# A change to a kernel

A Trainium2 kernel in Tile. Each change is traced through the code before it is run; then its result is given, and at the end why.

## The inputs

From the reference program:

~~~python
D_MODEL = 1024
BATCH = 1
SEQ = 512
DEPTH = 2
N_A_LAYERS = DEPTH // 2
N_B_LAYERS = DEPTH - N_A_LAYERS
PLE_DIM = 256
SSM_DIM = D_MODEL
SSM_GROUP_DIM = 16
SSM_GROUPS = SSM_DIM // SSM_GROUP_DIM
SSM_STATE = 64
SSM_CHUNK = 128
N_HEADS = 8
HEAD_DIM = 64
Q_BLOCK = 128
REL_BUCKETS = 32
REL_MAX_EXACT = REL_BUCKETS // 2
REL_MAX_DIST = 128
D_FF = 2816
CONV_WIDTH = 3
NEG_INF = -1e30
EPS = 1e-6
kernel_name = "yoco_s5_diffattn_convffn_hybrid"
~~~

The reference program's inputs, by name, type and shape:

~~~text
x: float32 [1, 512, 1024]
p: float32 [2, 1, 512, 256]
ssm_norm: float32 [1, 1024]
ssm_w_in: float32 [1, 1024, 1024]
ssm_log_dt: float32 [1, 64]
ssm_lambda_re: float32 [1, 64, 64]
ssm_lambda_im: float32 [1, 64, 64]
ssm_b_re: float32 [1, 64, 64, 16]
ssm_b_im: float32 [1, 64, 64, 16]
ssm_c_re: float32 [1, 64, 16, 64]
ssm_c_im: float32 [1, 64, 16, 64]
ssm_d: float32 [1, 1024]
ssm_w_glu: float32 [1, 1024, 2048]
kv_norm: float32 [1024]
kv_w: float32 [1024, 2048]
k_norm: float32 [64]
attn_norm: float32 [1, 1024]
attn_w_q: float32 [1, 1024, 1024]
q_norm: float32 [1, 64]
lambda_q1: float32 [1, 64]
lambda_k1: float32 [1, 64]
lambda_q2: float32 [1, 64]
lambda_k2: float32 [1, 64]
subln: float32 [1, 128]
attn_w_o: float32 [1, 1024, 1024]
rel_bias: float32 [32, 8]
ffn_norm: float32 [2, 1024]
ffn_w_up: float32 [2, 1024, 5632]
ffn_conv_w: float32 [2, 3, 5632]
ffn_conv_b: float32 [2, 5632]
ffn_w_down: float32 [2, 2816, 1024]
ple_norm: float32 [2, 1024]
ple_w_gate: float32 [2, 1024, 1024]
ple_w_proj: float32 [2, 256, 1024]
~~~

## The kernel

This version passes the check below.

~~~python
import math
from contextlib import ExitStack
import numpy as np
import concourse.bass as bass
import concourse.tile as tile
from concourse import mybir
from concourse.masks import make_identity
F32 = mybir.dt.float32
F32R = mybir.dt.float32r
BF16 = mybir.dt.bfloat16
AF = mybir.ActivationFunctionType
ALU = mybir.AluOpType
AX = mybir.AxisListType
PSUM = bass.MemoryType.PSUM
P = 128
D = 1024
T = 512
NT = T // P
KD = D // P
DFF = 2816
NF = DFF // P
PLE = 256
EPS = 1e-6
NH = 8
SSM_GROUPS = 64
HD = 64
REL = 32
NEG_INF = -1e30
BANKS = {"mm": 2, "sc": 2, "aux": 2, "tp": 2}
LAM_INIT = 0.8 - 0.6 * math.exp(-0.3)
def two_pi_parts():
    a = math.floor(2 * math.pi * 2 ** 9) / 2 ** 9
    b = math.floor((2 * math.pi - a) * 2 ** 21) / 2 ** 21
    return a, b, 2 * math.pi - a - b
MAGIC = 1.5 * 2.0 ** 23
TWO_PI = two_pi_parts()
LN2 = (math.floor(math.log(2.0) * 2 ** 14) / 2 ** 14, math.log(2.0) - math.floor(math.log(2.0) * 2 ** 14) / 2 ** 14)
PI_LOW = float(np.nextafter(np.float32(math.pi), np.float32(0)))
TURN = float(np.nextafter(np.float32(2 * math.pi), np.float32(0)))
class Trunk:
    def __init__(self, ctx, tc, io):
        self.tc, self.nc, self.io = tc, tc.nc, io
        nc = self.nc
        pool = lambda name, **k: ctx.enter_context(tc.tile_pool(name=name, **k))
        self.cpool = pool("const", bufs=1)
        self.wpool = pool("weights", bufs=6)
        self.npool = pool("norm", bufs=2)
        self.psum = pool("psum", bufs=1, space=PSUM)
        self.ident = self.cpool.tile([P, P], F32, name="ident")
        make_identity(nc, self.ident)
        self.flip = self.cpool.tile([P, P], F32, name="flip")
        self.mhalf = self.cpool.tile([P, 16], F32, name="mhalf")
        nc.vector.memset(self.mhalf, -0.5)
        self.xall = self.cpool.tile([P, NT, D], F32, name="x")
        self.x = [self.xall[:, t, :] for t in range(NT)]
        self.junk = self.cpool.tile([P, D], BF16, name="junk")
        self.hTh = self.cpool.tile([P, KD, T], F32R, name="hTh")
        self.hTl = self.cpool.tile([P, KD, T], F32R, name="hTl")
        self.cw = self.cpool.tile([P, 2 * NF, 4], F32, name="cw")
        self.neglam = self.cpool.tile([P, 1], F32, name="neglam")
        self.qgain = self.cpool.tile([P, 1], F32, name="qgain")
        self.gains = self.cpool.tile([P, 4, KD], F32, name="gains")
        self.nw = self.nb = 0
        self.later = []
    def bank(self, name, tag=None):
        if tag is None:
            tag = ("mm", "sc")[self.nb % 2]
            self.nb += 1
        return self.psum.tile([P, 512], F32, tag=tag, name=name, bufs=BANKS[tag])
    def stage(self, src):
        st = self.wpool.tile([P, 1024], F32, tag="wst", name=f"wst{self.nw}", bufs=5)
        self.nw += 1
        self.nc.sync.dma_start(st, src)
        return st
    def weight(self, src, g=None):
        return self.split(self.stage(src), g)
    def split(self, st, g=None):
        nc = self.nc
        hi = self.wpool.tile([P, 1024], F32R, tag="whi", name=f"hi_{st.name}")
        lo = self.wpool.tile([P, 1024], F32R, tag="wlo", name=f"lo_{st.name}")
        if g is None:
            nc.scalar.copy(hi, st)
            nc.vector.tensor_tensor(lo, st, hi.bitcast(F32), ALU.subtract)
            return hi, lo
        for k in range(2):
            c = slice(512 * k, 512 * k + 512)
            nc.scalar.activation(hi[:, c], st[:, c], AF.Copy, scale=g[:, k:k + 1])
            nc.vector.scalar_tensor_tensor(lo[:, c], st[:, c], g[:, k:k + 1], hi[:, c].bitcast(F32),
                                           ALU.mult, ALU.subtract)
        return hi, lo
    def weights(self, src, g=None):
        return [self.weight(src[k], None if g is None else g[:, 2 * k:2 * k + 2]) for k in range(KD // 2)]
    def mm3(self, out, lhs, rhs, start, stop):
        nc = self.nc
        (ah, al), (bh, bl) = lhs, rhs
        nc.tensor.matmul(out, ah, bh, start=start, stop=False)
        nc.tensor.matmul(out, ah, bl, start=False, stop=False)
        nc.tensor.matmul(out, al, bh, start=False, stop=stop)
    def norm(self, nm):
        nc = self.nc
        g = self.npool.tile([P, D], F32, tag="gain", name=f"g_{nm}")
        nc.sync.dma_start(g, self.io[nm].broadcast_to([P, D]))
        def step(t):
            rs = self.npool.tile([P, 1], F32, tag="rs", name=f"rs_{nm}{t}", bufs=4)
            nc.gpsimd.tensor_tensor(rs, self.mean_square(t, nm), self.mhalf[:, 0:1], ALU.pow)
            xn = self.npool.tile([P, D], F32, tag="xn", name=f"xn_{nm}{t}")
            nc.vector.scalar_tensor_tensor(xn, self.x[t], rs[:, 0:1], g, ALU.mult, ALU.mult)
            for c in range(2):
                self.turn(xn, t, c, nm)
        return step
    def mean_square(self, t, nm, on_dve=False):
        nc = self.nc
        ss = self.npool.tile([P, 1], F32, tag="ss", name=f"ss_{nm}{t}", bufs=4)
        if on_dve:
            nc.vector.tensor_tensor_reduce(self.junk, self.x[t], self.x[t], 1.0, 0.0, ALU.mult, ALU.add, ss)
        else:
            nc.scalar.activation(self.junk, self.x[t], AF.Square, accum_out=ss)
        ms = self.npool.tile([P, 1], F32, tag="ms", name=f"ms_{nm}{t}", bufs=4)
        nc.vector.tensor_scalar(ms, ss, 1.0 / D, EPS, ALU.mult, ALU.add)
        return ms
    def turn(self, x, t, c, nm, tag="tp"):
        ps = self.bank(f"tp_{nm}{t}_{c}", tag)
        for j in range(4):
            k = 4 * c + j
            self.nc.tensor.transpose(ps[:, j * P:(j + 1) * P], x[:, k * P:(k + 1) * P], self.ident)
        self.split_hT(ps, 4 * c, t)
    def split_hT(self, ps, k, t):
        oh = self.hTh[:, k:k + 4, t * P:(t + 1) * P]
        ol = self.hTl[:, k:k + 4, t * P:(t + 1) * P]
        src = ps.rearrange("p (k t) -> p k t", k=4)
        self.nc.scalar.copy(oh, src)
        self.nc.vector.tensor_tensor(ol, src, oh.bitcast(F32), ALU.subtract)
    def load_conv(self, i):
        self.nc.sync.dma_start(self.cw, self.io["conv"][i])
    def ffn(self, i, nxt, order=(0, 1), before=None, after=None):
        nc, tc, io = self.nc, self.tc, self.io
        with ExitStack() as ctx:
            fp = ctx.enter_context(tc.tile_pool(name=f"ffn{i}", bufs=2))
            inter = {}
            for a, b in ((0, 12), (12, NF)):
                fs = range(a, b)
                if a == 0:
                    fs = range(2, b)
                    w = [self.up_weights(i, f) for f in range(2)]
                    ps = [self.up_banks(i, f) for f in range(2)]
                    for hf in order:
                        for f in range(2):
                            self.up(ps[f], w[f], slice(hf * 256, hf * 256 + 256))
                    for f in range(2):
                        inter[f] = self.conv_gate(i, f, fp, ps[f])
                for f in fs:
                    if a == 0 and f == b - 4 and before:
                        before()
                    w = self.up_weights(i, f)
                    ps = self.up_banks(i, f)
                    self.up(ps, w, slice(0, T))
                    inter[f] = self.conv_gate(i, f, fp, ps)
                for nb in range(2):
                    last = b == NF and nb == 1
                    n = nxt() if last else None
                    w = [self.weight(io["w_down"][i, nb, k // 2]) for k in range(a, b, 2)]
                    wk = lambda k: [p.rearrange("p (k n) -> p k n", k=2)[:, k % 2, :] for p in w[(k - a) // 2]]
                    po = [self.bank(f"dn{i}_{a}_{nb}_{t}") for t in range(NT)]
                    mid = a + 6 if last else b
                    def down(k, t):
                        self.mm3(po[t], [z[:, t * P:(t + 1) * P] for z in inter[k]], wk(k), k == a, k == b - 1)
                    for k in range(a, mid):
                        for t in range(NT):
                            down(k, t)
                    for t in range(NT):
                        for k in range(mid, b):
                            down(k, t)
                        if last and t:
                            n(t - 1)
                        self.add_x(t, nb, po[t])
                    if last:
                        n(NT - 1)
                    if a == 0 and nb == 0 and after:
                        after()
            return n
    def up_weights(self, i, f):
        return [self.weight(self.io["w_up"][i, f, c]) for c in range(2)]
    def up_banks(self, i, f):
        return [self.bank(f"up{i}_{f}_{s}") for s in range(2)]
    def up(self, ps, w, c):
        for s in range(2):
            for k in range(KD):
                wk = [z.rearrange("p (k s n) -> p k s n", k=4, s=2)[:, k % 4, s, :] for z in w[k // 4]]
                self.mm3(ps[s][:, c], wk, (self.hTh[:, k, c], self.hTl[:, k, c]), k == 0, k == KD - 1)
    def conv_gate(self, i, f, fp, ps):
        nc = self.nc
        acc = []
        for s in range(2):
            n = f + s * NF
            c = fp.tile([P, T], F32, tag=f"acc{s}", name=f"acc{i}_{f}_{s}")
            nc.scalar.activation(c, ps[s], AF.Identity, bias=self.cw[:, n, 3:4], scale=self.cw[:, n, 2:3])
            nc.vector.scalar_tensor_tensor(c[:, 1:], ps[s][:, :T - 1], self.cw[:, n, 1:2], c[:, 1:], ALU.mult, ALU.add)
            nc.vector.scalar_tensor_tensor(c[:, 2:], ps[s][:, :T - 2], self.cw[:, n, 0:1], c[:, 2:], ALU.mult, ALU.add)
            acc.append(c)
        nc.scalar.activation(acc[0], acc[0], AF.Gelu_apprx_tanh)
        nc.vector.tensor_tensor(acc[1], acc[0], acc[1], ALU.mult)
        ih = fp.tile([P, T], F32R, tag="ih", name=f"ih{i}_{f}", bufs=14)
        il = fp.tile([P, T], F32R, tag="il", name=f"il{i}_{f}", bufs=14)
        nc.scalar.copy(ih, acc[1])
        nc.vector.tensor_tensor(il, acc[1], ih.bitcast(F32), ALU.subtract)
        return ih, il
    def ple(self, i, me, nxt):
        nc, tc, io = self.nc, self.tc, self.io
        with ExitStack() as ctx:
            pp = ctx.enter_context(tc.tile_pool(name=f"ple{i}", bufs=2))
            pT = self.weight(io["pT"][i])
            pk = lambda k, t: [z.rearrange("p (k t) -> p k t", k=2)[:, k, t * P:(t + 1) * P] for z in pT]
            for nb in range(2):
                n = nxt() if nb else None
                wp = self.weight(io["w_proj"][i, nb, 0])
                wpk = lambda k: [z.rearrange("p (k n) -> p k n", k=2)[:, k, :] for z in wp]
                w = self.weights(io["w_gate"][i, nb], self.gains[:, 2 + i])
                pg = [self.bank(f"pg{i}_{nb}_{t}") for t in range(NT)]
                if nb:
                    for t in range(NT):
                        self.project_k(pg[t], w, t, 0, KD // 2)
                for t in range(NT):
                    pr = self.bank(f"pr{i}_{nb}_{t}", "aux")
                    for k in range(2):
                        self.mm3(pr, pk(k, t), wpk(k), k == 0, k == 1)
                    self.project_k(pg[t], w, t, KD // 2 if nb else 0, KD)
                    if nb and t:
                        n(t - 1)
                    s = pp.tile([P, 512], F32, tag="sg", name=f"sg{i}_{nb}_{t}")
                    nc.scalar.activation(s, pg[t], AF.Sigmoid, scale=me.rs[:, t:t + 1])
                    nc.vector.tensor_tensor(s, pr, s, ALU.mult)
                    self.add_x(t, nb, s)
            n(NT - 1)
            return n
    def ssm_load(self, sp):
        nc, io = self.nc, self.io
        xk = io["x"].rearrange("t p d -> (t p) d").rearrange("(k j) d -> k j d", j=4)
        par = sp.tile([P, 292], F32, name="s5", bufs=1)
        st = []
        for j in range(4):
            nc.sync.dma_start(self.x[j], xk[:, j, :])
            if j == 0:
                nc.sync.dma_start(par, io["s5"])
            st.append(self.stage(io["w_in"][0, j]))
        self.gssm, self.maskS, self.dskip = par[:, :8], par[:, 8:10], par[:, 10:42]
        self.lr, self.li, self.grid, self.dsrc = par[:, 42:74], par[:, 74:106], par[:, 106:130], par[:SSM_GROUPS, 130:]
        self.arena = [self.wpool.tile([P, D], F32, tag="wst", name=f"arena{n}", bufs=5) for n in range(2)]
        return st
    def ssm_dt(self, sp):
        nc, V = self.nc, self.nc.vector
        dsrc = self.dsrc
        self.halfpi = sp.tile([P, 1], F32, name="halfpi", bufs=1)
        V.memset(self.halfpi, math.pi / 2)
        V.memset(dsrc[:, 161:162], math.e)
        nc.gpsimd.tensor_tensor(dsrc[:, 160:161], dsrc[:, 161:162], dsrc[:, 160:161], ALU.pow)
        V.tensor_scalar(dsrc[:, 128:160], dsrc[:, 128:160], dsrc[:, 160:161], None, ALU.mult)
        dps = self.bank("dt", "sc")
        nc.tensor.matmul(dps[:, :32], dsrc[:, :128], dsrc[:, 128:160], start=True, stop=True)
        self.dt = self.arena[1][:, 64:96]
        V.tensor_copy(self.dt, dps[:, :32])
    def ssm_params(self, sp):
        nc, io = self.nc, self.io
        n = [0, 0]
        arena, arena2 = self.arena
        def tl(shape=None):
            if shape is None:
                n[1] += 1
                if n[1] > 32:
                    return arena2[:, 888 + 32 * (n[1] - 33):888 + 32 * (n[1] - 32)]
                return arena[:, 32 * (n[1] - 1):32 * n[1]]
            n[0] += 1
            return sp.tile(list(shape), F32, name=f"sp{n[0]}", bufs=1)
        V, A_, S_, M_ = nc.vector, ALU.add, ALU.subtract, ALU.mult
        def tt(a, b, op, o=None):
            o = tl() if o is None else o
            V.tensor_tensor(o, a, b, op)
            return o
        def ts(a, s1, op0, s2=None, op1=None, o=None):
            o = tl() if o is None else o
            if op1 is None:
                V.tensor_scalar(o, a, s1, None, op0)
            else:
                V.tensor_scalar(o, a, s1, s2, op0, op1)
            return o
        lr, li, grid = self.lr, self.li, self.grid
        halfpi, dt = self.halfpi, self.dt
        mag = self.exp(tt(lr, dt, M_), tl, sp.tile([P, 32], mybir.dt.int32, name="sp_int", bufs=1))
        th = tt(li, dt, M_)
        t = tl()
        turns = ts(th, 1.0 / (2 * math.pi), M_, MAGIC, A_, t)
        V.tensor_scalar(turns, turns, MAGIC, None, S_)
        r = th
        for cst in TWO_PI:
            o = tl()
            V.scalar_tensor_tensor(o, turns, -cst, r, M_, A_)
            r = o
        r = ts(r, PI_LOW, ALU.min, -PI_LOW, ALU.max)
        sn, cs, ab = tl(), tl(), tl()
        nc.scalar.activation(ab, r, AF.Abs)
        nc.scalar.activation(sn, r, AF.Sin)
        nc.scalar.activation(cs, ab, AF.Sin, bias=halfpi[:, 0:1], scale=-1.0)
        oc = tl((P, 2, 32, 4))
        pw = lambda i: (oc[:, 0, :, i - 1], oc[:, 1, :, i - 1])
        cm = [tl() for _ in range(4)]
        def cmul(a, b, o):
            for t, x, y in zip(cm, (a[0], a[1], a[0], a[1]), (b[0], b[1], b[1], b[0])):
                tt(x, y, M_, t)
            tt(cm[0], cm[1], S_, o[0])
            tt(cm[2], cm[3], A_, o[1])
        tt(mag, cs, M_, pw(1)[0])
        tt(mag, sn, M_, pw(1)[1])
        cmul(pw(1), pw(1), pw(2))
        cmul(pw(2), pw(1), pw(3))
        cmul(pw(2), pw(2), pw(4))
        m2 = tt(mag, mag, M_)
        self.mag4 = tt(m2, m2, M_, tl((P, 32)))
        den = tt(tt(lr, lr, M_), tt(li, li, M_), A_)
        rden = tl()
        V.reciprocal(rden, den)
        wc = tl((P, 2, 32, 4))
        f = (wc[:, 0, :, 3], wc[:, 1, :, 3])
        am1 = ts(pw(1)[0], -1.0, A_)
        ai = pw(1)[1]
        tt(tt(tt(am1, lr, M_), tt(ai, li, M_), A_), rden, M_, f[0])
        tt(tt(tt(ai, lr, M_), tt(am1, li, M_), S_), rden, M_, f[1])
        for j in range(3):
            cmul(f, pw(3 - j), (wc[:, 0, :, j], wc[:, 1, :, j]))
        self.wc, self.oc = wc, oc
        ph = ts(r, 2.0 / math.pi, M_)
        q = ts(ph, MAGIC, A_, MAGIC, S_)
        ph = tt(ph, q, S_)
        hi = tl()
        V.tensor_copy(hi.bitcast(F32R), ph)
        lo = tt(ph, hi, S_)
        fr = tl((P, 32, 24))
        big = [P, 32, 24]
        g3 = grid.rearrange("p (o n) -> p o n", o=1).broadcast_to(big)
        bc = lambda z: z.rearrange("p (n o) -> p n o", o=1).broadcast_to(big)
        V.tensor_tensor(fr, g3, bc(hi), M_)
        rn = arena2[:, 120:888].rearrange("p (q n) -> p q n", q=32)
        V.tensor_scalar(rn, fr, MAGIC, MAGIC, A_, S_)
        V.tensor_tensor(fr, fr, rn, S_)
        V.tensor_tensor(rn, g3, bc(lo), M_)
        V.tensor_tensor(fr, fr, rn, A_)
        self.frac = fr
        self.toep = [sp.tile([P, 512], F32, name=f"toep{n}", bufs=1) for n in range(2)]
        for t in self.toep:
            nc.gpsimd.memset(t, 0.0)
        self.decay = [sp.tile([P, 512], F32, name=f"decay{n}", bufs=1) for n in range(2)]
        self.first = tl((P, P))
        nc.gpsimd.memset(self.first, 1.0)
        nc.gpsimd.memset(self.first[:, 0:1], 0.0)
        self.magic = tl((P, 1))
        nc.gpsimd.memset(self.magic, MAGIC)
    def exp(self, x, tl, itile):
        V, A_, S_, M_ = self.nc.vector, ALU.add, ALU.subtract, ALU.mult
        n, r, p = tl(), tl(), tl()
        V.tensor_scalar(x, x, 88.0, -87.0, ALU.min, ALU.max)
        V.tensor_scalar(n, x, 1.0 / math.log(2.0), MAGIC, M_, A_)
        V.tensor_scalar(n, n, MAGIC, None, S_)
        V.scalar_tensor_tensor(r, n, -LN2[0], x, M_, A_)
        V.scalar_tensor_tensor(r, n, -LN2[1], r, M_, A_)
        V.tensor_scalar(p, r, 1.0 / 5040, 1.0 / 720, M_, A_)
        V.tensor_tensor(p, p, r, M_)
        for c in (1.0 / 120, 1.0 / 24, 1.0 / 6, 0.5, 1.0):
            V.scalar_tensor_tensor(p, p, c, r, A_, M_)
        V.tensor_scalar(n, n, 127.0, 2.0 ** 23, A_, M_)
        V.tensor_copy(itile, n)
        V.scalar_tensor_tensor(p, p, 1.0, itile.bitcast(F32), A_, M_)
        return p
    def ssm_tables(self, sp, b):
        nc = self.nc
        fr = self.frac[:, 4 * b:4 * b + 4, :]
        sh = [P, 4, 8, 16]
        s = sp.tile([P, 512], F32, tag="ang", name=f"ang{b}", bufs=1)
        v = s.rearrange("p (q a b) -> p q a b", q=4, a=8)
        a = fr[:, :, :8].rearrange("p q (a o) -> p q a o", o=1).broadcast_to(sh)
        c = fr[:, :, 8:].rearrange("p q (o b) -> p q o b", o=1).broadcast_to(sh)
        nc.vector.tensor_tensor(v, a, c, ALU.add)
        r = sp.tile([P, 512], F32, tag="rnd", name=f"rnd{b}", bufs=1)
        nc.scalar.activation(r, s, AF.Identity, bias=self.magic[:, 0:1])
        nc.vector.scalar_tensor_tensor(s, r, MAGIC, s, ALU.subtract, ALU.subtract)
        sn = sp.tile([P, 512], F32, tag="sin", name=f"sin{b}", bufs=2)
        cs = sp.tile([P, 512], F32, tag="cos", name=f"cos{b}", bufs=2)
        dk = self.decay[b % 2]
        for q in range(4):
            c = slice(q * P, (q + 1) * P)
            nc.scalar.activation(dk[:, c], self.first, AF.Copy, scale=self.mag4[:, 4 * b + q:4 * b + q + 1])
        nc.scalar.activation(sn, s, AF.Sin, scale=-TURN)
        nc.scalar.activation(r, s, AF.Abs)
        nc.scalar.activation(cs, r, AF.Sin, bias=self.halfpi[:, 0:1], scale=-TURN)
        return cs, sn, dk
    def cprod(self, sp, coef, mat, b, nm, conj):
        V, n = self.nc.vector, 4
        sh = [P, 4, n, 16]
        o = sp.tile([P, 2, 4, n, 16], F32, tag=f"{nm}c", name=f"{nm}c{b}", bufs=1)
        k = [coef[:, r, 4 * b:4 * b + 4, :].rearrange("p q (n o) -> p q n o", o=1).broadcast_to(sh) for r in range(2)]
        m = [mat[:, r].rearrange("p q (o c) -> p q o c", o=1).broadcast_to(sh) for r in range(2)]
        t = sp.tile([P, 4, n, 16], F32, tag=f"{nm}t", name=f"{nm}t{b}", bufs=1)
        V.tensor_tensor(o[:, 0], k[0], m[0], ALU.mult)
        V.tensor_tensor(t, k[1], m[1], ALU.mult)
        V.tensor_tensor(o[:, 0], o[:, 0], t, ALU.subtract)
        t = sp.tile([P, 4, n, 16], F32, tag=f"{nm}t", name=f"{nm}t2_{b}", bufs=1)
        V.tensor_tensor(o[:, 1], k[0], m[1], ALU.mult)
        V.tensor_tensor(t, k[1], m[0], ALU.mult)
        if conj:
            V.scalar_tensor_tensor(o[:, 1], o[:, 1], -1.0, t, ALU.mult, ALU.subtract)
        else:
            V.tensor_tensor(o[:, 1], o[:, 1], t, ALU.add)
        return o
    def pad(self, dst, src):
        for g in range(2):
            self.nc.scalar.activation(dst[:, :, :, g, :], src, AF.Copy, scale=self.maskS[:, g:g + 1])
    def ssm_coefs(self, sp, b):
        bc = sp.tile([P, 2, 2, 4, 16], F32, tag="bc", name=f"bc{b}", bufs=2)
        self.nc.sync.dma_start(bc, self.io["s5_bc"][b])
        return bc, self.cprod(sp, self.wc, bc[:, 0], b, "w", True), self.cprod(sp, self.oc, bc[:, 1], b, "o", False)
    def ssm_prep(self, sp, b, coefs):
        nc = self.nc
        bc, wc, oc = coefs
        wp = sp.tile([P, 8, 4, 2, 16], F32, tag="wp", name=f"wp{b}", bufs=1)
        self.pad(wp, wc.rearrange("p r q n c -> p (r q) n c"))
        op = sp.tile([P, 8, 5, 2, 16], F32, tag="op", name=f"op{b}", bufs=2)
        self.pad(op[:, :, 1:], oc.rearrange("p r q n c -> p (r q) n c"))
        self.pad(op[:, :, 0:1], bc[:, 1].rearrange("p r q (o c) -> p (r q) o c", o=1))
        op = op.rearrange("p (r q) n g c -> p r q (n g c)", r=2)
        wp = wp.rearrange("p (r q) n g c -> p r q (n g c)", r=2)
        ctrl = sp.tile([P, 2, 512], F32, tag="ctrl", name=f"ctrl{b}", bufs=2)
        for r in range(2):
            ps = self.bank(f"ct{b}_{r}", "tp")
            for q in range(4):
                nc.tensor.transpose(ps[:, q * P:(q + 1) * P], wp[:, r, q, :], self.ident)
            nc.scalar.copy(ctrl[:, r, :], ps)
        return ctrl, wp, op
    def ssm_toep(self, sp, b, wp, op):
        nc = self.nc
        ps = self.bank(f"toep{b}", "tp")
        for q in range(4):
            for r in range(2):
                nc.tensor.matmul(ps[:32, q * P:(q + 1) * P], wp[:, r, q, 96:128], op[:, r, q, 0:128],
                                 start=(r == 0), stop=(r == 1))
        toep = self.toep[b % 2]
        tv = toep.rearrange("p (q n) -> p q n", q=4)
        pv = ps.rearrange("p (q n) -> p q n", q=4)
        dm = sp.tile([32, 4, 32], F32, tag="dm", name=f"dm{b}", bufs=1)
        nc.gpsimd.tensor_tensor(dm, self.ident[:32, :32].rearrange("p (o c) -> p o c", o=1).broadcast_to([32, 4, 32]),
                                self.dskip[:32, 4 * b:4 * b + 4].rearrange("p (q o) -> p q o", o=1).broadcast_to([32, 4, 32]),
                                ALU.mult)
        nc.scalar.copy(tv[:32, :, 32:], pv[:32, :, 32:])
        nc.vector.tensor_tensor(tv[:32, :, :32], pv[:32, :, :32], dm, ALU.add)
        for j in range(1, 4):
            nc.scalar.copy(tv[32 * j:32 * j + 32, :, 32 * j:], tv[:32, :, :P - 32 * j])
        return toep
    def ssm_turn_u(self, sp, b, U):
        nc = self.nc
        ps = self.bank(f"ut{b}", "tp")
        for q in range(4):
            nc.tensor.transpose(ps[:, q * P:(q + 1) * P], U[:, (4 * b + q) * P:(4 * b + q + 1) * P], self.ident)
        uc = sp.tile([P, 512], F32, tag="uc", name=f"uc{b}", bufs=2)
        nc.scalar.copy(uc, ps)
        return uc
    def ssm_inputs(self, b, uc, ctrl):
        v = [self.bank(f"v{b}_{r}", "aux") for r in range(2)]
        for r in range(2):
            for q in range(4):
                c = slice(q * P, (q + 1) * P)
                self.nc.tensor.matmul(v[r][:, c], ctrl[:, r, c], uc[:, c], start=True, stop=True)
        return v
    def ssm_states(self, sp, b, v, tab):
        nc, V = self.nc, self.nc.vector
        cs, sn, dk = tab
        za = self.npool.tile([P, 2, 512], F32, tag="xn", name=f"za{b}")
        zb = self.npool.tile([P, 2, 512], F32, tag="xn", name=f"zb{b}")
        k4 = lambda z: z.rearrange("p (q k) -> p q k", q=4)
        new = lambda z: k4(z)[:, :, 1:]
        old = lambda z: k4(z)[:, :, :P - 1]
        zero = lambda z: nc.gpsimd.memset(z.rearrange("p r (q k) -> p r q k", q=4)[:, :, :, 0:1], 0.0)
        zero(za)
        V.tensor_tensor(new(za[:, 0]), old(v[0]), old(cs), ALU.mult)
        V.tensor_tensor(new(zb[:, 1]), old(v[0]), old(sn), ALU.mult)
        V.tensor_tensor(new(zb[:, 0]), old(v[1]), old(sn), ALU.mult)
        V.tensor_tensor(new(za[:, 1]), old(v[1]), old(cs), ALU.mult)
        V.tensor_tensor(new(za[:, 0]), new(za[:, 0]), new(zb[:, 0]), ALU.subtract)
        V.tensor_tensor(new(za[:, 1]), new(za[:, 1]), new(zb[:, 1]), ALU.add)
        for r in range(2):
            V.tensor_tensor_scan(zb[:, r], dk, za[:, r], 0.0, ALU.mult, ALU.add)
        xs = self.npool.tile([P, 2, 512], F32, tag="gain", name=f"xs{b}")
        xz = sp.tile([P, 2, 512], F32, tag="xz", name=f"xz{b}", bufs=1)
        zero(xs)
        zero(xz)
        V.tensor_tensor(new(xs[:, 0]), new(zb[:, 0]), old(cs), ALU.mult)
        V.scalar_tensor_tensor(new(xs[:, 1]), new(zb[:, 0]), -1.0, old(sn), ALU.mult, ALU.mult)
        V.tensor_tensor(new(xz[:, 0]), new(zb[:, 1]), old(sn), ALU.mult)
        V.tensor_tensor(new(xz[:, 1]), new(zb[:, 1]), old(cs), ALU.mult)
        return xs, xz
    def ssm_out(self, sp, b, op, toep, uc, xs):
        nc = self.nc
        y = self.bank(f"y{b}", "tp")
        for q in range(4):
            c = slice(q * P, (q + 1) * P)
            nc.tensor.matmul(y[:, c], uc[:, c], toep[:, c], start=True, stop=False)
            for z in xs:
                for r in range(2):
                    nc.tensor.matmul(y[:, c], z[:, r, c], op[:, r, q, 32:], start=False, stop=(r == 1 and z is xs[1]))
        g = sp.tile([P, 4, 4, 32], F32, tag="g", name=f"g{b}", bufs=2)
        nc.scalar.activation(g.rearrange("p i q e -> p q i e"), y.rearrange("p (q i e) -> p q i e", q=4, i=4),
                             AF.Gelu_apprx_tanh)
        return g
    def ssm_turn(self, b, g):
        nc, V = self.nc, self.nc.vector
        ps = self.bank(f"gt{b}", "tp")
        for i in range(4):
            nc.tensor.transpose(ps[:, i * P:(i + 1) * P], g[:, i].rearrange("p q e -> p (q e)"), self.ident)
        oh = self.hTh[:, b, :].rearrange("p (k i) -> p i k", i=4)
        ol = self.hTl[:, b, :].rearrange("p (k i) -> p i k", i=4)
        src = ps.rearrange("p (i k) -> p i k", i=4)
        nc.scalar.copy(oh, src)
        V.tensor_tensor(ol, src, oh.bitcast(F32), ALU.subtract)
    def ssm(self, nxt):
        nc, tc, io = self.nc, self.tc, self.io
        with ExitStack() as ctx:
            sp = ctx.enter_context(tc.tile_pool(name="ssm", bufs=1))
            st = self.ssm_load(sp)
            n = Raw(self, "ssm")
            u0 = Accumulate(self, io["w_in"][0], "u0")
            for c in range(2):
                for j in range(4):
                    self.turn(self.x[j], j, c, "ssm", ("tp", "aux")[j % 2])
                if c == 0:
                    self.ssm_dt(sp)
                for k in range(4):
                    if k % 2 == 0:
                        i = 2 * c + k // 2
                        u0.w.append(self.split(st[i], self.gssm[:, 2 * i:2 * i + 2]))
                    u0.step(4 * c + k)
            for j in range(4):
                n.scale(j, True)
            U = self.xall.rearrange("p a b -> p (a b)")
            Uv = U.rearrange("p (q j e) -> p q j e", j=4, e=32)
            def done(nb):
                def f(j, ps):
                    nc.scalar.activation(Uv[:, nb * 16:(nb + 1) * 16, j, :], ps.rearrange("p (q e) -> p q e", e=32),
                                         AF.Copy, scale=n.rs[:, j:j + 1])
                return f
            for j in range(4):
                done(0)(j, u0.ps[j])
            self.ssm_params(sp)
            gv = Accumulate(self, io["w_glu"][0], "gv0")
            tab, coefs, prep, toep, uc, ins, xs, gs = ({} for _ in range(8))
            on = lambda n: 0 <= n < 8
            for b in range(-2, 11):
                if on(b + 2):
                    coefs[b + 2] = self.ssm_coefs(sp, b + 2)
                if on(b):
                    xs[b] = self.ssm_states(sp, b, ins[b], tab[b])
                if on(b + 1):
                    uc[b + 1] = self.ssm_turn_u(sp, b + 1, U)
                    prep[b + 1] = self.ssm_prep(sp, b + 1, coefs[b + 1])
                    toep[b + 1] = self.ssm_toep(sp, b + 1, *prep[b + 1][1:])
                if on(b - 3):
                    gv.step(b - 3)
                if on(b - 1):
                    self.ssm_turn(b - 1, gs[b - 1])
                if on(b + 1):
                    ins[b + 1] = self.ssm_inputs(b + 1, uc[b + 1], prep[b + 1][0])
                if on(b):
                    gs[b] = self.ssm_out(sp, b, prep[b][2], toep[b], uc[b], xs[b])
                if b == 0:
                    self.project(io["w_in"][1], "u1", True, done(1), self.gssm)
                if on(b + 2):
                    tab[b + 2] = self.ssm_tables(sp, b + 2)
            self.load_x()
            self.load_conv(0)
            for nb in range(2):
                val = {}
                def keep(t, ps):
                    if t % 2 == 0:
                        val[t // 2] = sp.tile([P, 2, 512], F32, tag="ctrl", name=f"val{nb}_{t}", bufs=2)
                    nc.scalar.copy(val[t // 2][:, t % 2], ps)
                def gate(t, ps):
                    s = sp.tile([P, 512], F32, tag="g", name=f"gate{nb}_{t}", bufs=2)
                    nc.scalar.activation(s, ps, AF.Sigmoid)
                    nc.vector.tensor_tensor(s, s, val[t // 2][:, t % 2], ALU.mult)
                    self.add_x(t, nb, s)
                if nb == 0:
                    for t in range(NT):
                        keep(t, gv.ps[t])
                else:
                    self.project(io["w_glu"][nb], f"gv{nb}", False, keep)
                self.project(io["w_glu"][nb + 2], f"gg{nb}", True, gate, nxt=nxt if nb else None, split=KD // 2 - 2 * nb)
    def load_tables(self):
        nc, io = self.nc, self.io
        a = self.tab = self.wpool.tile([P, D], F32, tag="wst", name="tables_in", bufs=5)
        nc.vector.memset(a[:REL + 1, 640:640 + NH], NEG_INF)
        nc.sync.dma_start(a[:REL, 640:640 + NH], io["rel_bias"])
        nc.sync.dma_start(a[:REL + 1, :640], io["onehot"])
        nc.sync.dma_start(a[:, 704:704 + 4 * HD], io["lam"].broadcast_to([P, 4 * HD]))
        nc.sync.dma_start(a[:, 960:962], io["qk_norm"])
        nc.sync.dma_start(self.gains, io["gains"])
        nc.sync.dma_start(self.flip, io["flip"])
    def tables(self):
        nc, io, V = self.nc, self.io, self.nc.vector
        a = self.tab
        b = self.wpool.tile([P, D], F32, tag="wst", name="tables_out", bufs=5)
        lv, qk = a[:, 704:704 + 4 * HD], a[:, 960:962]
        for c0, c1 in ((0, 512), (512, 640)):
            ps = self.bank(f"rel{c0}", "tp")
            nc.tensor.matmul(ps[:NH, :c1 - c0], a[:REL + 1, 640:640 + NH], a[:REL + 1, c0:c1], start=True, stop=True)
            V.tensor_copy(b[:NH, c0:c1], ps[:NH, :c1 - c0])
        self.rel = nc.dram_tensor("rel_scratch", (NH, 640), F32).ap()
        nc.sync.dma_start(self.rel, b[:NH, :640])
        lv = lv.rearrange("p (a b d) -> p a b d", a=2, b=2)
        pr = b[:, 640:640 + 2 * HD].rearrange("p (a d) -> p a d", a=2)
        sm, ee, ex = (b[:, 768 + 2 * n:770 + 2 * n] for n in range(3))
        V.tensor_tensor(pr, lv[:, :, 0, :], lv[:, :, 1, :], ALU.mult)
        V.tensor_reduce(sm, pr, AX.X, ALU.add)
        V.memset(ee, math.e)
        nc.gpsimd.tensor_tensor(ex, ee, sm, ALU.pow)
        V.scalar_tensor_tensor(self.neglam, ex[:, 1:2], -LAM_INIT, ex[:, 0:1], ALU.add, ALU.subtract)
        V.scalar_tensor_tensor(self.qgain, qk[:, 0:1], HD ** -0.5, qk[:, 1:2], ALU.mult, ALU.mult)
    def strip(self, dst):
        src = bass.AP(self.rel.tensor, self.rel.offset, [[1, P], [640, NH], [1, T]])
        self.nc.scalar.dma_start(dst, src)
    def rhs(self, w, k):
        return [z.rearrange("p (k n) -> p k n", k=2)[:, k % 2, :] for z in w[k // 2]]
    def hT(self, k, t):
        c = slice(t * P, (t + 1) * P)
        return self.hTh[:, k, c], self.hTl[:, k, c]
    def project(self, src, nm, by_tokens, done, gain=None, nxt=None, split=KD // 2):
        n = nxt() if nxt else None
        w = self.weights(src, gain)
        if by_tokens:
            ps = [self.bank(f"{nm}_{t}") for t in range(NT)]
            for t in range(NT):
                self.project_k(ps[t], w, t, 0, split)
            for t in range(NT):
                self.project_k(ps[t], w, t, split, KD)
                if n and t:
                    n(t - 1)
                done(t, ps[t])
            if n:
                n(NT - 1)
            return
        acc = Accumulate(self, src, nm, w)
        for k in range(KD):
            acc.step(k)
        for t in range(NT):
            done(t, acc.ps[t])
    def flush(self):
        todo, self.later = self.later, []
        for f in todo:
            f()
    def project_t(self, w, nm, t, tag=None):
        ps = self.bank(f"{nm}_{t}", tag)
        self.project_k(ps, w, t, 0, KD)
        return ps
    def project_k(self, ps, w, t, k0, k1):
        for k in range(k0, k1):
            self.mm3(ps, self.hT(k, t), self.rhs(w, k), k == 0, k == KD - 1)
    def head_norm(self, ps, nb, t, dst, ap, nm, scale, ident, me):
        nc = self.nc
        v3 = lambda z: z.rearrange("p (a d) -> p a d", d=HD)
        kn = ap.tile([P, 512], F32, tag="tmp", name=f"{nm}n{nb}_{t}", bufs=3)
        nc.scalar.activation(kn, ps, AF.Square)
        ss = ap.tile([P, 8], F32, tag="ss", name=f"{nm}s{nb}_{t}", bufs=4)
        nc.vector.tensor_reduce(ss, v3(kn), AX.X, ALU.add)
        nc.vector.tensor_scalar(ss, ss, 1.0 / HD, me.em[:, t:t + 1], ALU.mult, ALU.add)
        rs = ap.tile([P, 8, 1], F32, tag="rs", name=f"{nm}r{nb}_{t}", bufs=4)
        nc.gpsimd.tensor_tensor(rs[:, :, 0], ss, self.mhalf[:, :8], ALU.pow)
        nc.vector.tensor_tensor(v3(kn), v3(ps), rs.broadcast_to([P, 8, HD]), ALU.mult)
        def rest():
            tp = self.bank(f"{nm}t{nb}_{t}", "tp")
            for j in range(4):
                nc.tensor.transpose(tp[:, j * P:(j + 1) * P], kn[:, j * P:(j + 1) * P], ident)
            out = dst[:, 4 * nb:4 * nb + 4, t * P:(t + 1) * P]
            src = tp.rearrange("p (h t) -> p h t", h=4)
            if scale is None:
                nc.scalar.copy(out, src)
            else:
                nc.scalar.activation(out, src, AF.Copy, scale=scale)
        self.later.append(rest)
    def attention(self, me, nxt):
        nc, tc, io = self.nc, self.tc, self.io
        with ExitStack() as ctx:
            ap = ctx.enter_context(tc.tile_pool(name="attn", bufs=1))
            strip = ap.tile([P, NH, T], F32, name="strip")
            kT = ap.tile([P, NH, T], F32, name="kT")
            qT = ap.tile([P, NH, T], F32, name="qT")
            v = ap.tile([P, NT, NH * 2 * HD], F32, name="v")
            sg = ap.tile([P, P], F32, name="sublng")
            c = (qT, kT, v, strip, sg, ap)
            def block(nm, src, g, done):
                w = self.weights(src, g)
                tag = None if nm[-1] == "0" else "mm"
                def unit(t):
                    ps = self.project_t(w, nm, t, tag)
                    self.flush()
                    done(t, ps)
                return [lambda t=t: unit(t) for t in range(NT)]
            def keys(n):
                return block(f"k{n}", io["kv_w"][n], self.gains[:, 0], lambda t, ps: self.head_norm(ps, n, t, kT, ap, "k", None, self.ident, me))
            def values(n):
                def done(t, ps):
                    nc.scalar.activation(v[:, t, n * 512:(n + 1) * 512], ps, AF.Copy, scale=me.rs[:, t:t + 1])
                return block(f"v{n}", io["kv_w"][2 + n], self.gains[:, 0], done)
            def queries(n):
                return block(f"q{n}", io["w_q"][n], self.gains[:, 1],
                             lambda t, ps: self.head_norm(ps, n, t, qT, ap, "q", self.qgain[:, 0:1], self.flip, me))
            for b in (keys, queries, values):
                for f in b(0):
                    f()
                if b is keys:
                    self.strip(strip)
                    nc.scalar.dma_start(sg, io["subln"].broadcast_to([P, P]))
            todo = []
            for b in (keys, queries, values):
                todo += [lambda b=b, t=t: self.later_block(b, t)() for t in range(NT)]
            self.flush()
            nc.vector.tensor_scalar(sg, sg, 1.0 - LAM_INIT, None, ALU.mult)
            self.heads(0, c, todo, lambda qb: None)
            self.flush()
            wo = self.weights(io["w_o"][0])
            self.load_conv(1)
            def out(qb):
                todo.append(lambda: (self.turn_out(1, qb, v), self.add_x(qb, 0, self.project_t(wo, "wo0", qb, "mm"))))
            todo = [lambda qb=qb: self.turn_out(0, qb, v) for qb in range(NT)]
            self.heads(1, c, todo, out)
            self.project(io["w_o"][1], "wo1", True, lambda t, ps: self.add_x(t, 1, ps), nxt=nxt)
    def later_block(self, b, t):
        if t == 0:
            self.blk = b(1)
        return self.blk[t]
    def heads(self, hb, c, todo, done):
        work = [(qb, i) for qb in reversed(range(NT)) for i in range(4)]
        rate = len(todo) / sum(qb + 1 for qb, i in work)
        due, prev = 0.0, None
        for cur in work + [None]:
            if cur:
                qb, i = cur
                if i == 0:
                    po = self.bank(f"o{qb}_{hb}", "aux")
                    r0 = c[-1].tile([P, 4], F32, tag="r0", name=f"r0_{qb}_{hb}", bufs=2)
                st = (qb, i, po, r0, self.scores(qb, 4 * hb + i, r0[:, i:i + 1], c))
                due += rate * (qb + 1)
            while todo and (due >= 0.999 or not cur):
                todo.pop(0)()
                due -= 1
            if prev:
                qb, i, po_, r0_, s = prev
                self.values(qb, 4 * hb + i, po_[:, i * P:(i + 1) * P], s, c)
                if i == 3:
                    self.sub_norm(qb, hb, po_, r0_, c)
                    done(qb)
            prev = st if cur else None
        while todo:
            todo.pop(0)()
    def scores(self, qb, h, r0, c):
        nc = self.nc
        qT, kT, v, strip, sg, ap = c
        w = (qb + 1) * P
        nm = f"{qb}_{h}"
        s = self.npool.tile([P, 2, T], F32, tag=("xn", "gain")[h % 2], name=f"s{nm}")
        mx = ap.tile([P, 2], F32, tag="mx", name=f"mx{nm}", bufs=4)
        sm = ap.tile([P, 2], F32, tag="sm", name=f"sm{nm}", bufs=4)
        for c in range(2):
            ps = self.bank(f"s{nm}_{c}", "sc")
            r = slice(c * HD, (c + 1) * HD)
            nc.tensor.matmul(ps[:, :w], qT[r, h, qb * P:(qb + 1) * P], kT[r, h, :w], start=True, stop=True)
            nc.vector.tensor_tensor_reduce(s[:, c, :w], ps[:, :w], strip[:, h, T - w:], -1.0, 3e38,
                                           ALU.add, ALU.min, mx[:, c:c + 1])
            nc.scalar.activation(s[:, c, :w], s[:, c, :w], AF.Exp, bias=mx[:, c:c + 1], scale=-1.0,
                                 accum_out=sm[:, c:c + 1])
        r1 = ap.tile([P, 2], F32, tag="r1", name=f"r1{nm}", bufs=4)
        nc.vector.reciprocal(r1[:, 0:1], sm[:, 1:2])
        nc.vector.tensor_scalar(r1[:, 1:2], sm[:, 0:1], r1[:, 0:1], self.neglam[:, 0:1], ALU.mult, ALU.mult)
        nc.vector.reciprocal(r0, sm[:, 0:1])
        nc.vector.scalar_tensor_tensor(s[:, 0, :w], s[:, 1, :w], r1[:, 1:2], s[:, 0, :w], ALU.mult, ALU.add)
        return s[:, 0]
    def values(self, qb, h, po, s, c):
        nc = self.nc
        v, ap = c[2], c[-1]
        w = (qb + 1) * P
        pt = self.bank(f"pt{qb}_{h}", "tp")
        for k in range(qb + 1):
            nc.tensor.transpose(pt[:, k * P:(k + 1) * P], s[:, k * P:(k + 1) * P], self.ident)
        aT = ap.tile([P, 512], F32, tag="tmp", name=f"aT{qb}_{h}", bufs=3)
        nc.scalar.copy(aT[:, :w], pt[:, :w])
        for k in range(qb + 1):
            nc.tensor.matmul(po, aT[:, k * P:(k + 1) * P], v[:, k, h * P:(h + 1) * P], start=(k == 0), stop=(k == qb))
    def sub_norm(self, qb, hb, po, r0, c):
        nc = self.nc
        v, sg, ap = c[2], c[4], c[5]
        sq = ap.tile([P, 4], F32, tag="osq", name=f"osq{qb}_{hb}", bufs=2)
        for i in range(4):
            nc.scalar.activation(self.junk[:, i * P:(i + 1) * P], po[:, i * P:(i + 1) * P], AF.Square,
                                 scale=r0[:, i:i + 1], accum_out=sq[:, i:i + 1])
        nc.vector.tensor_scalar(sq, sq, 1.0 / P, EPS, ALU.mult, ALU.add)
        rs = ap.tile([P, 4], F32, tag="ors", name=f"ors{qb}_{hb}", bufs=2)
        nc.gpsimd.tensor_tensor(rs, sq, self.mhalf[:, :4], ALU.pow)
        nc.vector.tensor_tensor(rs, rs, r0, ALU.mult)
        for i in range(4):
            nc.vector.scalar_tensor_tensor(v[:, qb, (4 * hb + i) * P:(4 * hb + i + 1) * P], po[:, i * P:(i + 1) * P],
                                           rs[:, i:i + 1], sg, ALU.mult, ALU.mult)
    def turn_out(self, hb, qb, v):
        tp = self.bank(f"ot{qb}_{hb}", "tp")
        for i in range(4):
            self.nc.tensor.transpose(tp[:, i * P:(i + 1) * P], v[:, qb, (4 * hb + i) * P:(4 * hb + i + 1) * P], self.flip)
        self.split_hT(tp, 4 * hb, qb)
    def add_x(self, t, nb, ps):
        xs = self.x[t][:, nb * 512:(nb + 1) * 512]
        self.nc.vector.tensor_tensor(xs, ps, xs, ALU.add)
    def load_x(self, ts=range(NT)):
        for t in ts:
            self.nc.sync.dma_start(self.x[t], self.io["x"][t])
    def store_t(self, t):
        self.nc.sync.dma_start(self.io["out"][t], self.x[t])
class Raw:
    def __init__(self, k, nm):
        self.k, self.nm = k, nm
        self.rs, self.em = (k.npool.tile([P, NT], F32, tag=n, name=f"{n}_{nm}") for n in ("rsx", "em"))
    def __call__(self, t):
        for c in range(2):
            self.k.turn(self.k.x[t], t, c, self.nm)
        self.scale(t)
    def scale(self, t, on_dve=False):
        k = self.k
        ms = k.mean_square(t, self.nm, on_dve)
        k.nc.gpsimd.tensor_tensor(self.rs[:, t:t + 1], ms, k.mhalf[:, 0:1], ALU.pow)
        k.nc.vector.tensor_scalar(self.em[:, t:t + 1], ms, EPS, None, ALU.mult)
class Accumulate:
    def __init__(self, k, src, nm, w=None):
        self.k, self.src, self.nm, self.w = k, src, nm, w or []
        self.ps = None
    def step(self, k):
        if self.ps is None:
            self.ps = [self.k.bank(f"{self.nm}_{t}") for t in range(NT)]
        if k // 2 >= len(self.w):
            self.w.append(self.k.weight(self.src[k // 2]))
        for t in range(NT):
            self.k.mm3(self.ps[t], self.k.hT(k, t), self.k.rhs(self.w, k), k == 0, k == KD - 1)
def onehot():
    n = np.arange(T)
    f = np.float32
    big = np.maximum(n, REL // 2).astype(f)
    large = REL // 2 + (np.log(big / f(REL // 2)) / f(math.log(8.0)) * f(REL // 2)).astype(np.int32)
    bucket = np.where(n < REL // 2, n, np.minimum(large, REL - 1))
    o = np.zeros((REL + 1, 640), f)
    for m in range(640):
        o[bucket[511 - m] if m <= 511 else REL, m] = 1.0
    return o
def pack(inp):
    a = {k: np.asarray(v) for k, v in inp.items()}
    c = np.ascontiguousarray
    def rhs(w):
        k, n = w.shape[-2:]
        w = w.reshape(w.shape[:-2] + (k // 256, 2, 128, n // 512, 512))
        r = w.ndim - 5
        return c(w.transpose(*range(r), r + 3, r + 0, r + 2, r + 1, r + 4)).reshape(w.shape[:r] + (n // 512, k // 256, 128, 1024))
    L = a["ffn_w_up"].shape[0]
    o = {"x": c(a["x"].reshape(NT, P, D))}
    up = a["ffn_w_up"].reshape(L, 2, 4, P, 2, NF, P)
    o["w_up"] = c(up.transpose(0, 5, 1, 3, 2, 4, 6)).reshape(L, NF, 2, P, 1024)
    o["w_down"] = rhs(a["ffn_w_down"])
    o["w_gate"] = rhs(a["ple_w_gate"])
    o["w_proj"] = rhs(a["ple_w_proj"])
    cw = np.concatenate([a["ffn_conv_w"], a["ffn_conv_b"][:, None]], 1).reshape(L, 4, 2 * NF, P)
    o["conv"] = c(cw.transpose(0, 3, 2, 1))
    o["pT"] = c(a["p"].reshape(L, T, 2, P).transpose(0, 3, 2, 1)).reshape(L, P, 1024)
    for i in range(L):
        o[f"ffn_g{i}"] = a["ffn_norm"][i:i + 1]
    st = lambda n: a[n][0].reshape(32, 2, 64).transpose(1, 2, 0).reshape(P, 32)
    gi = np.arange(SSM_GROUPS)[:, None]
    sel = np.concatenate([gi % 2 == np.arange(P)[None] // 64, gi // 2 == np.arange(32)[None]], 1).astype(np.float32)
    grid = np.tile(np.concatenate([16 * np.arange(8), np.arange(16)]).astype(np.float32), (P, 1))
    mask = (np.arange(P)[:, None] // 64 == np.arange(2)[None]).astype(np.float32)
    dsk = np.tile(a["ssm_d"][0].reshape(32, 32).T, (4, 1))
    cols = lambda g: g.reshape(KD, P).T
    dt = np.zeros((P, 162), np.float32)
    dt[:SSM_GROUPS, :160] = sel
    dt[:SSM_GROUPS, 160] = a["ssm_log_dt"][0]
    o["s5"] = np.concatenate([cols(a["ssm_norm"]), mask, dsk, st("ssm_lambda_re"), st("ssm_lambda_im"), grid, dt], 1)
    bm = lambda n: a[n][0].reshape(32, 2, 64, 16).transpose(1, 2, 0, 3).reshape(P, 8, 4, 16)
    cm = lambda n: a[n][0].reshape(32, 2, 16, 64).transpose(1, 3, 0, 2).reshape(P, 8, 4, 16)
    bc = np.stack([bm("ssm_b_re"), bm("ssm_b_im"), cm("ssm_c_re"), cm("ssm_c_im")], 0)
    o["s5_bc"] = c(bc.transpose(2, 1, 0, 3, 4)).reshape(8, P, 2, 2, 4, 16)
    o["w_in"] = rhs(a["ssm_w_in"][0])
    o["w_glu"] = rhs(a["ssm_w_glu"][0])
    o["kv_w"] = rhs(a["kv_w"])
    o["w_q"] = rhs(a["attn_w_q"][0])
    o["w_o"] = rhs(a["attn_w_o"][0])
    o["gains"] = c(np.stack([cols(g) for g in (a["kv_norm"], a["attn_norm"], *a["ple_norm"])], 1))
    o["subln"] = a["subln"]
    o["lam"] = np.concatenate([a[n] for n in ("lambda_q1", "lambda_k1", "lambda_q2", "lambda_k2")], 1)
    o["qk_norm"] = c(np.stack([np.tile(a["q_norm"][0], 2), np.tile(a["k_norm"], 2)], 1))
    o["rel_bias"] = a["rel_bias"]
    o["onehot"] = onehot()
    o["flip"] = np.eye(P, dtype=np.float32)[::-1]
    return o
def trunk(tc, io):
    with ExitStack() as ctx:
        k = Trunk(ctx, tc, io)
        k.ssm(lambda: k.norm("ffn_g0"))
        n = k.ffn(0, lambda: Raw(k, "ple0"), before=k.load_tables, after=k.tables)
        n = k.ple(0, n, lambda: Raw(k, "kvq"))
        k.attention(n, lambda: k.norm("ffn_g1"))
        n = k.ffn(1, lambda: Raw(k, "ple1"))
        k.ple(1, n, lambda: k.store_t)
def kernel(**inputs):
    import concourse.bacc as bacc
    from concourse.bass_utils import run_bass_kernel_spmd
    nc = bacc.Bacc("TRN2", target_bir_lowering=False, num_devices=1)
    arrays, io = {}, {}
    for name, a in pack(inputs).items():
        a = np.ascontiguousarray(a)
        arrays[f"in_{name}"] = a
        io[name] = nc.dram_tensor(f"in_{name}", a.shape, mybir.dt.from_np(a.dtype), kind="ExternalInput").ap()
    io["out"] = nc.dram_tensor("out_0", (NT, P, D), F32, kind="ExternalOutput").ap()
    with tile.TileContext(nc) as tc:
        trunk(tc, io)
    r = run_bass_kernel_spmd(nc, [arrays], core_ids=[0])
    return r.results[0]["out_0"].reshape(1, T, D)
~~~

## The check

Each version is built for the chip and then run in the instruction-level simulator with its race detector on. The run must end, and the outputs must be finite and agree with the reference within bounds. A version can fail by a data race, a semaphore race, a deadlock, NaN or inf, wrong values, a read of memory that it has not written, or a refusal by the build. The simulator fills memory that was never written with NaN and refuses most reads of bytes that still belong to an earlier tile. Tile gives a tile its slot at its first write; tiles of one tag take their slots in the order in which the code first writes them, while other ready work may be reordered; a deadlock over slots is found when the kernel is built.

## Change 1, to the kernel above

~~~diff
--- before.py
+++ after.py
@@ -712,46 +712,65 @@
                 if b is keys:
                     self.strip(strip)
                     nc.scalar.dma_start(sg, io["subln"].broadcast_to([P, P]))
-            todo = []
-            for b in (keys, queries, values):
-                todo += [lambda b=b, t=t: self.later_block(b, t)() for t in range(NT)]
+            units = lambda b: [lambda t=t: self.later_block(b, t)() for t in range(NT)]
             self.flush()
             nc.vector.tensor_scalar(sg, sg, 1.0 - LAM_INIT, None, ALU.mult)
-            self.heads(0, c, todo, lambda qb: None)
-            self.flush()
-            wo = self.weights(io["w_o"][0])
-            self.load_conv(1)
+            self.heads(0, c, [], units(keys) + units(queries), lambda qb: None)
+            wo = []
+            def turn():
+                self.flush()
+                wo.extend(self.weights(io["w_o"][0]))
+                self.load_conv(1)
+                for qb in reversed(range(NT)):
+                    self.turn_out(0, qb, v)
             def out(qb):
-                todo.append(lambda: (self.turn_out(1, qb, v), self.add_x(qb, 0, self.project_t(wo, "wo0", qb, "mm"))))
-            todo = [lambda qb=qb: self.turn_out(0, qb, v) for qb in range(NT)]
-            self.heads(1, c, todo, out)
-            self.project(io["w_o"][1], "wo1", True, lambda t, ps: self.add_x(t, 1, ps), nxt=nxt)
+                if qb:
+                    todo.append(lambda: self.turn_out(1, qb, v))
+                    todo.append(lambda: self.add_x(qb, 0, self.project_t(wo, "wo0", qb, "mm")))
+            todo = []
+            self.heads(1, c, units(values) + [turn], todo, out)
+            n = nxt()
+            w = self.weights(io["w_o"][1])
+            ps = [self.bank(f"wo1_{t}") for t in range(NT)]
+            for t in range(NT):
+                self.project_k(ps[t], w, t, 0, 4)
+            self.turn_out(1, 0, v)
+            self.add_x(0, 0, self.project_t(wo, "wo0", 0, "aux"))
+            for t in range(NT):
+                self.project_k(ps[t], w, t, 4, KD)
+                if t:
+                    n(t - 1)
+                self.add_x(t, 1, ps[t])
+            n(NT - 1)
+            return n
     def later_block(self, b, t):
         if t == 0:
             self.blk = b(1)
         return self.blk[t]
-    def heads(self, hb, c, todo, done):
+    def heads(self, hb, c, first, todo, done, lag=2):
         work = [(qb, i) for qb in reversed(range(NT)) for i in range(4)]
         rate = len(todo) / sum(qb + 1 for qb, i in work)
-        due, prev = 0.0, None
-        for cur in work + [None]:
-            if cur:
-                qb, i = cur
+        due, st = 0.0, []
+        for n in range(len(work) + lag):
+            if n < len(work):
+                qb, i = work[n]
                 if i == 0:
                     po = self.bank(f"o{qb}_{hb}", "aux")
                     r0 = c[-1].tile([P, 4], F32, tag="r0", name=f"r0_{qb}_{hb}", bufs=2)
-                st = (qb, i, po, r0, self.scores(qb, 4 * hb + i, r0[:, i:i + 1], c))
-                due += rate * (qb + 1)
-            while todo and (due >= 0.999 or not cur):
+                st.append((qb, i, po, r0, self.scores(qb, 4 * hb + i, r0[:, i:i + 1], c)))
+                due += rate * (qb + 1) if rate else 1.0
+            if n < lag:
+                for f in first[n::lag]:
+                    f()
+            while todo and (due >= 0.999 or n >= len(work)):
                 todo.pop(0)()
                 due -= 1
-            if prev:
-                qb, i, po_, r0_, s = prev
+            if n >= lag:
+                qb, i, po_, r0_, s = st[n - lag]
                 self.values(qb, 4 * hb + i, po_[:, i * P:(i + 1) * P], s, c)
                 if i == 3:
                     self.sub_norm(qb, hb, po_, r0_, c)
                     done(qb)
-            prev = st if cur else None
         while todo:
             todo.pop(0)()
     def scores(self, qb, h, r0, c):
~~~

### Trace

1. The diff, in order.
 - `todo` of 12 units (keys, queries, values) becomes `units(keys) + units(queries)` for `heads(0, ...)`. This touches kT, qT, tag `tmp` and the `mm` bank.
 - The lines `self.flush()`, `wo = ...` and `self.load_conv(1)` between the two `heads` calls go. They move into `turn()`, the fifth entry of `first` for `heads(1, ...)`, which also does `turn_out(0, qb, v)` into hTh/hTl k 0..3.
 - `out(qb)` queues two entries and skips qb 0.
 - `self.project(io["w_o"][1], ...)` is written out by hand: four banks of `mm`/`sc`, qb 0 turned in the middle, `wo0_0` in `aux`.
 - `heads` takes `first` and `lag=2`, and keeps `st` as a list. This touches tags `xn`, `gain`, `r0`, `mx`, `sm`, `r1` and `aux`.

2. Lag and slots of the score tiles. `s` uses `("xn", "gain")[h % 2]` with 2 buffers. At n=2, scores of item 2 (h=2, `xn`) are written while item 0 (h=0, `xn`) is still unread by `values`. That is two `xn` tiles in two slots. At n=4 item 4 needs a slot, and item 0 was consumed at n=2. Items 1 and 3 do the same in `gain`. The tags fit.

3. `r0` and `po`. Item 4 (n=4) creates the second `r0` and `po`; items 2 and 3 of the first group finish at n=4 and n=5, where `sub_norm` reads them. The third pair comes at n=8. Two buffers and two `aux` banks suffice. `mx`, `sm` and `r1` have 4 buffers and are consumed inside `scores`.

4. Schedule of `heads(0)`. `rate = 8 / 40 = 0.2`. Due grows by 0.8, 0.6, 0.4 and 0.2 per item, reaching 3.2, 5.6, 7.2 and 8.0 after the four groups. The first pop is at n=1 (1.6), a middle one at n=4, and the eighth unit (queries, t=3) at n=15, where the total reaches 8.0, or just after through `n >= len(work)`.

5. What does the last query unit leave behind? `unit(t)` does `ps = self.project_t(...)`, then `self.flush()`, then `done(t, ps)`. For queries `done` is `head_norm`, which ends with `self.later.append(rest)`. Only `rest` writes `out = dst[:, 4 * nb:4 * nb + 4, t * P:(t + 1) * P]`. So after unit q1 t=3, the write to qT[:, 4:8, 384:512] is only a closure in `self.later`. The flush of that unit ran before the append and handled t=2. The keys are complete: q1 t=0 flushed k1 t=3.

6. Who runs that closure before heads 4..7 read it? After n=15, `heads(0)` has only `values` of items 13, 14 and 15, `sub_norm` and `done`, here `lambda qb: None`. None calls `flush`. The old line `self.flush()` after `self.heads(0, ...)` is deleted. Next is `self.heads(1, c, units(values) + [turn], todo, out)`.

7. In `heads(1)`, n=0 gives `qb, i = work[0]` = (3, 0). The code first runs `self.scores(3, 4, ...)`, whose first matmul is `nc.tensor.matmul(ps[:, :w], qT[r, h, qb * P:(qb + 1) * P], kT[r, h, :w], ...)`, with h=4 and columns 384:512. Only afterwards comes `for f in first[n::lag]: f()`, where v1 unit 0 calls `self.flush()`. So the read of qT[0:64, 4, 384:512] stands ahead of its only writer in program order.

8. Could another write fill those bytes earlier? `queries(0)` wrote heads 0..3 only (nb=0). Units q1 t=0..2 wrote heads 4..7, columns 0:384. Nothing memsets qT. Could scheduling save it by hoisting `rest`? Traced order makes `rest` a writer after a reader, so dependency tracking holds the write behind the matmul. The read therefore takes place before the write on every schedule. qT lives in the pool `attn`, opened after the SSM, FFN and PLE pools closed, so the bytes are either an earlier tile's leftovers or never written. Either is an uninitialised read.

9. `first[n::lag]` in `heads(1)`. The list is v0, v1, v2, v3, turn (indices 0..4). n=0 runs indices 0, 2, 4: v0, v2, turn. n=1 runs 1, 3: v1, v3. So `turn` runs before value units 1 and 3. It runs `turn_out(0, qb, v)` for qb 3..0, which through `split_hT(tp, 0, qb)` overwrites hTh/hTl[:, 0:4, all tokens]. Units 1 and 3 then do `project_t`, reading `self.hT(k, t)` for k=0..7, and half of their contraction is attention output instead of x. v[:, 1, 512:] and v[:, 3, 512:] come out wrong. That is a second certain fault, giving finite wrong values, but its instructions come after the matmul of step 7.

10. Weight slots. `whi`/`wlo` have 6 buffers. At n=0 the value weights hold 4, and `turn` asks for 4 of `wo`. `wo` 2 and 3 wait for v1 and v3, traced later. Those units need hT (from `turn_out`, which uses no `wo`), a `mm` bank and the value weights already held. No step of them needs `wo` 2 or 3, so no cycle forms so long as ready work can pass. At the end `w` needs 4 beside `wo`'s 4: `project_k(ps[t], w, t, 0, 4)` uses w[0] and w[1], six tiles in all; `wo0_0` frees `wo` before w[2] and w[3] are used. That closes.

11. Tag `tmp` with 3 buffers. The pending `kn` of q3 holds one slot while `aT` of items 13, 14 and 15 pass through the other two in turn, each released by its own matmuls. The `rest` transposes need a `tp` bank, of which two exist. No deadlock shows.

12. The tail. `wo1` takes four banks from `mm` and `sc`, two each; `turn_out(1, 0, v)` uses `tp`; `wo0_0` uses `aux`, released by the last `sub_norm`. `add_x(0, 0)` precedes `n(0)`, and `n(t - 1)` follows `add_x(t - 1, 1)`. Engines and memories are unchanged: TensorE writes PSUM, and VectorE and ScalarE evacuate it, as the Trainium skill's PSUM page allows. In `out`, the empty `todo` gives rate 0, so due grows by 1.0 and the appended entries run; `wo` is filled at n=0 first.

13. Weighing. Two certain faults exist: the lost flush (steps 5 to 8), met by the first scores of the second half, and the interleaved `turn` (step 9), which would show only as numbers at the end. The first is met earlier in execution. Since the bytes read were not written by qT's writer, the simulator should refuse the read. Forecast: the version fails on the read of qT[:, 4, 384:512] before it is written.

Verdict before the run: it reads memory that it has not written, or goes out of bounds (chance of passing: 2 in 100).

### Result

The version read memory that it had not written, or went out of bounds.

~~~text
RuntimeError: Attempt to read data for sbuf tensor qT_5322 (id: 662) accessed memory that's potentially conflicting with
  - il0_12_3775 (line 203, 
~~~

## Trying a fix

Steps 5 to 8 found this. `qT_5322` (id 662) is the tile read; `il0_12_3775`, with line 203, is the earlier `ffn0` tile whose bytes it still holds. The message is cut after that. Step 9's out-of-order `turn` is mended too, with contiguous slices of `first`.

~~~diff
--- before.py
+++ after.py
@@ -717,4 +717,5 @@
             nc.vector.tensor_scalar(sg, sg, 1.0 - LAM_INIT, None, ALU.mult)
             self.heads(0, c, [], units(keys) + units(queries), lambda qb: None)
+            self.flush()
             wo = []
             def turn():
@@ -752,4 +753,5 @@
         rate = len(todo) / sum(qb + 1 for qb, i in work)
         due, st = 0.0, []
+        size = -(-len(first) // lag)
         for n in range(len(work) + lag):
             if n < len(work):
@@ -761,5 +763,5 @@
                 due += rate * (qb + 1) if rate else 1.0
             if n < lag:
-                for f in first[n::lag]:
+                for f in first[n * size:(n + 1) * size]:
                     f()
             while todo and (due >= 0.999 or n >= len(work)):
~~~

The flush writes qT[:, 4:8, 384:512] before the first score of the second half. With five entries, `size` is 3: v0, v1, v2 run at n=0, then v3 and `turn` at n=1, before any `values` call at n=2. `wo` needs two of the slots the value weights free, which v3 now precedes. The tail still interleaves eight weight pairs over six slots, but its order is unchanged and that build passed. Chance of passing: 91 in 100.

The patched version passed the check.

The run confirms that both repairs together pass; neither was tested alone, and the patched version was not run on a chip. The patch puts the late write ahead of its reader. It keeps the lag and the split work lists, and gives up the alternation of `first`: v0, v1 and v2 at n=0, v3 and `turn` at n=1. The `self.flush()` inside `turn` now has nothing left to run, since the value units append no closure.

## Why change 1 failed

The deciding rule comes from the code: a closure in `self.later` orders nothing until it is called, so it must be emitted ahead of its reader; a writer traced after the reader is only held behind it. Before the change, the value units ran in `heads(0, ...)` right after the query units, and the first of them called `self.flush()`, which ran the closure of q1 t=3. The change moved the value units into `heads(1, ...)`, behind the first `self.scores`. The `self.flush()` between the two `heads` calls had nothing left to run before the change, but it would have run this closure had it stayed there.

A chip would be harmed too: by the code, the head 4 scores for the last query block would use leftover FFN bytes as queries (not run).

The trace in hindsight. The forecast before the first run was right. Steps 5 to 7 decided it.
Step 4 is false in "a middle one at n=4": due is 0.2 after n=3 and 0.8 at n=4, below 0.999, so the fourth pop comes at n=5 (1.4).
Step 12 is wrong that the `aux` bank for `wo0_0` is released by the last `sub_norm`: `aux` has two banks, and the one of query block 1 is free after that block's `sub_norm`.
Steps 6 and 13 name the deleted `self.flush()` and miss that the old code flushed this closure earlier, in the first value unit.
The message settles step 8's doubt: the bytes belonged to an earlier FFN tile.
Step 9's second fault is real in the printed code, but no message showed it. The patched version does not have it: its slices are 0:3 and 3:5, so `turn` runs last. Step 10's slot order with `turn` ahead of v1 and v3 built, since the failing version reached execution, but no run carried it to the end.

To carry over. When a change moves or removes a flush of a deferred-work list, or moves a unit of work that calls the flush, follow the last appended closure to the first read of what it writes, and check that a flush is traced between them.
